# A change to a kernel

A Trainium2 kernel in raw Bass. Each change is traced through the code before it is run; then its result is given, and at the end why.

## The inputs

From the reference program:

~~~python
D_MODEL = 2048
BATCH = 1
SEQ = 512
DEPTH = 1
HEAD_DIM = 64
N_HEADS_A = 16
N_HEADS_B = 16
N_KV_B = 2
REP_B = N_HEADS_B // N_KV_B
D_A = N_HEADS_A * HEAD_DIM
D_B = N_HEADS_B * HEAD_DIM
D_KV_B = N_KV_B * HEAD_DIM
D_MIX = D_A + D_B
IN_COLS = 3 * D_A + D_B + 2 * D_KV_B
N_ALIBI = N_HEADS_A + N_HEADS_B
DILATED_CFG = ((128, 1), (512, 4), (2048, 16))
SWA_WINDOW = 128
BLK = 128
D_FF = -(-(8 * D_MODEL) // (3 * 256)) * 256
EPS = 1e-6
kernel_name = "hybrid_dilated_swa_sink_alibi"
_drawn_inputs = setup_inputs
def setup_inputs(seed: int = 0) -> dict:
    key = jax.random.key(seed)
    ks = jax.random.split(key, 12)
    f32 = jnp.float32
    x = jax.random.normal(ks[0], (BATCH, SEQ, D_MODEL), f32)
    attn_norm = 1.0 + 0.05 * jax.random.normal(ks[1], (DEPTH, D_MODEL), f32)
    w_in = jax.random.normal(ks[2], (DEPTH, D_MODEL, IN_COLS), f32) * D_MODEL ** -0.5
    sinks = 0.5 * jax.random.normal(ks[3], (DEPTH, N_HEADS_B), f32)
    out_norm_a = 1.0 + 0.05 * jax.random.normal(ks[4], (DEPTH, D_A), f32)
    out_norm_b = 1.0 + 0.05 * jax.random.normal(ks[5], (DEPTH, D_B), f32)
    w_out = jax.random.normal(ks[6], (DEPTH, D_MIX, D_MODEL), f32) * D_MIX ** -0.5
    ffn_norm = 1.0 + 0.05 * jax.random.normal(ks[7], (DEPTH, D_MODEL), f32)
    w_gate = jax.random.normal(ks[8], (DEPTH, D_MODEL, D_FF), f32) * D_MODEL ** -0.5
    w_up = jax.random.normal(ks[9], (DEPTH, D_MODEL, D_FF), f32) * D_MODEL ** -0.5
    w_down = jax.random.normal(ks[10], (DEPTH, D_FF, D_MODEL), f32) * D_FF ** -0.5
    final_norm = 1.0 + 0.05 * jax.random.normal(ks[11], (D_MODEL,), f32)
    return {"x": x, "attn_norm": attn_norm, "w_in": w_in, "sinks": sinks,
            "out_norm_a": out_norm_a, "out_norm_b": out_norm_b, "w_out": w_out,
            "ffn_norm": ffn_norm, "w_gate": w_gate, "w_up": w_up, "w_down": w_down,
            "final_norm": final_norm}
def setup_inputs(seed=0):
    import zlib
    import numpy as np
    out = dict(_drawn_inputs(seed))
    spreads = {}
    factors = {}
    for name, (base, spread) in spreads.items():
        noise = np.random.default_rng([zlib.crc32(name.encode()), seed]).standard_normal(out[name].shape)
        drawn = base * np.exp(spread * noise) if base else spread * noise
        out[name] = __import__('jax').numpy.asarray(drawn.astype(out[name].dtype))
    for name, factor in factors.items():
        out[name] = (out[name] * factor).astype(out[name].dtype)
    return out
~~~

## The kernel

This version passes the check below. Parts that the changes do not touch are left out, as marked.

~~~python
import numpy as np
import concourse.bass as bass
from concourse import mybir
from concourse.alu_op_type import AluOpType as ALU
ACT = mybir.ActivationFunctionType
AX_X = mybir.AxisListType.X
F32 = mybir.dt.float32
F32R = mybir.dt.float32r
BYTES = 4
P = 128
SEQ = 512
D = 2048
DH = 64
HEADS = 16
D_A = HEADS * DH
D_KV = 2 * DH
IN_COLS = 3 * D_A + D_A + 2 * D_KV
FF = 5632
EPS = 1e-6
NT = SEQ // P
KD = D // P
NC = D // SEQ
PAIRS = HEADS // 2
RING = 4
AHEAD = RING - 1
UNIT = 512
WINDOW = 128
BIG = 1.0e30
FLOOR = 3.0e38
U_KVB = 0
U_PAIR = 8
U_OUT = U_PAIR + 16 * PAIRS
U_DOWN = U_OUT + 64
TILES = FF // P
CHUNK = 8
CHUNKS = (TILES - 4) // CHUNK
U_LAST = U_DOWN + 4 * CHUNK * CHUNKS
G_MIX = 8
G_DOWN = G_MIX + NC
TAKEN_MIX = 4 * G_DOWN
TAKEN_DOWN = TAKEN_MIX + 16 * CHUNKS
DOUBLES = KD // 4
QUAD = 7
HALF = SEQ // 2
RING_T = 3
ALL_T = DOUBLES * TILES
FIRST = [(0, 0), (0, 1), (0, 2), (1, 0), (1, 1), (1, 2), (0, 3), (1, 3)]
MIX_PLACE = (1, 3, 2, 0)
LOOP_G = 6
BANK_Q, BANK_K, BANK_V = 0, 1, 4
BANK_S = (2, 3)
BANK_PT, BANK_O = 5, 7
BANK_G = (0, 4, 6, 1)
BANK_X = (2, 3, 5, 7)
BANK_SET = (BANK_G, BANK_X)
X_PARTS = ((0, 1), (1, 2), (2, 3), (3, 4), (4, 5), (5, 6), (6, 8), (8, 10), (10, 12), (12, 14), (14, 16))
X_ORDER = ("x0", "w0", "x1", "x2", "x3", "w1", "x4", "x5", "w2", "x6", "w3", "x7", "x8", "w4", "x9", "w5", "x10", "w6", "w7")
HEAD_START = (("h", 0), ("w", 0), ("h", 1), ("h", 2), ("h", 3), ("w", 1), ("h", 4), ("h", 5), ("w", 2), ("h", 6), ("h", 7),
              ("w", 3), ("h", 8), ("h", 9), ("w", 4), ("h", 10), ("h", 11), ("l", 0), ("w", 5), ("h", 12), ("h", 13), ("w", 6), ("h", 14),
              ("h", 15), ("l", 1), ("w", 7), ("w", 8), ("l", 2), ("r", 0), ("w", 9), ("l", 3), ("r", 1), ("w", 10), ("r", 2))
CB_KB, CB_VB = 32, 33
BANK_KB, BANK_VB = 2, 3
WARM = 12
FIRST_SQ = NT
LAST = [(t, n) for n in range(NC) for t in (0, 1)] + [(t, n) for t in (2, 3) for n in range(NC)]
LAST_BANK = (0, 4, 6, 1, 2, 3, 5, 7)
PRODUCTS = [(1, 6, 0, 0), (4, 0, 0, 1), (0, 4, 1, 0), (6, 3, 1, 1), (2, 5, 2, 0), (3, 1, 2, 1), (5, 2, 3, 0)]
BOTH, CROSS, OTHER, SPREAD = 0, 1, 2, 3
SEVEN = [(0, 4, 4), (6, 3, 5), (5, 2, 6), (2, 5, 1), (3, 1, 2), (1, 6, 0), (4, 0, 3)]
SEVEN_BANK = (0, 4, 6, 1, 2, 3, 5)
WIDE_ORDER = ((("both", 0, QUAD), ("low", 0, QUAD)), (("low", 0, QUAD), ("both", 0, QUAD)),
              (("both", 0, QUAD), ("low", 0, QUAD)), (("low", 0, 4), ("both", 0, QUAD), ("low", 4, QUAD)))
POSTS = 5
BANK_R2 = 7
SPREAD_T = 25
S_A = [(3, 2, 0, 0, 512, 768), (2, 3, 0, 0, 384, 384), (0, 3, 384, 0, 128, 0), (1, 2, 0, 0, 256, 128)]
S_B = [(0, 2, 0, 0, 128, 0), (1, 2, 128, 0, 256, 128), (2, 3, 0, 128, 256, 384), (3, 3, 256, 256, 256, 640)]
E_A = {b: (e, k0) for b, _, _, k0, _, e in S_A}
E_B = {b: (e, k0) for b, _, _, k0, _, e in S_B}
PT_A = [[(0, (0, 1, 2, 3), 0)], [(1, (1, 2, 3), 0), (3, (3,), 384)], [(2, (2, 3), 0)]]
PT_B = [[(0, (0, 1), 0), (1, (1, 2), 256)], [(2, (2, 3), 0), (3, (3,), 256)]]
ROUNDS = 10
HEAD = [("A", 0, 0), ("A", 1, 3), ("B", 0, 6), ("B", 1, 8)]
def build(nc, x, x_turned, gain_cols, w_in, sinks, w_out, w_gu, w_down, final_norm, c_dist, c_lnm, c_band, c_slope, c_ident, x_mid, gu_mid, out):
    spot = [(nc.sbuf_base + 63) // 64 * 64]
    def sb(name, shape, dt=F32, at=None):
        place = spot[0] if at is None else at
        size = int(np.prod(shape[1:])) * BYTES
        t = nc.alloc_sbuf_tensor_at(name, shape, dt, offset=place)
        if at is None:
            spot[0] = place + (size + 31) // 32 * 32
        assert place + size <= nc.sbuf_usable_end, name
        ends[name] = place + size
        return t
    ends = {}
    ident = sb("ident", [P, P])
    ones = sb("ones", [P, P])
    gains = sb("gains", [P, 2 * KD + 2 * PAIRS])
    sink = sb("sink", [P, HEADS])
    neg_sink = sb("neg_sink", [P, HEADS])
    slope = sb("slope", [P, 2 * HEADS])
    half = sb("half", [P, 8])
    tick = sb("tick", [P, 20])
    sums = sb("sums", [P, NT, NC])
    total = sb("total", [P, NT])
    mean = sb("mean", [P, 8])
    inv = sb("inv", [P, 8])
    neg_gain = sb("neg_gain", [P, KD])
    r2_sign = sb("r2_sign", [P, NT])
    place_w = spot[0]
    spot[0] += 1024
    raw = sb("raw", [P, RING, UNIT])
    w_hi = sb("w_hi", [P, RING, UNIT], F32R)
    w_lo = sb("w_lo", [P, RING, UNIT], F32R)
    place_x = spot[0]
    h_hi = sb("h_hi", [P, KD, SEQ], F32R)
    place_y = spot[0]
    h_lo = sb("h_lo", [P, KD, SEQ], F32R)
    place_o = spot[0]
    o_t = sb("o_t", [P, 2 * PAIRS, SEQ])
    place_g = spot[0]
    act_hi = sb("act_hi", [P, 4, SEQ], F32R)
    act_lo = sb("act_lo", [P, 4, SEQ], F32R)
    kb_all = sb("kb_all", [P, SEQ], at=place_g)
    vb_all = sb("vb_all", [P, NT, P], at=place_g + 2048)
    x_first = sb("x_first", [P, KD, SEQ], at=place_o)
    place_att = spot[0]
# ... lines 128 to 149 left out
    T_SIZE, RAW_SIZE, S_SIZE = 14336, 9216, 7168
# ... lines 151 to 174 left out
    junk_last = sb("junk_last", [P, SEQ], at=place_x)
# ... lines 176 to 180 left out
    down_hi = sb("down_hi", [P, CHUNK, SEQ], F32R, at=place_s)
    down_lo = sb("down_lo", [P, CHUNK, SEQ], F32R, at=place_s + 16384)
    x_res = sb("x_res", [P, NT, D], at=place_s + 32768)
    g_fin = sb("g_fin", [P, D], at=place_att)
    o_fin = sb("o_fin", [P, NC, SEQ], at=place_att + 8192)
    last_hi = sb("last_hi", [P, 12, SEQ], F32R, at=place_att + 16384)
    last_lo = sb("last_lo", [P, 12, SEQ], F32R, at=place_att + 40960)
    bank = [nc.alloc_psum_tensor(f"bank{i}", [P, 512], F32) for i in range(8)]
    def sem(name):
        return nc.alloc_semaphore(name)
# ... lines 191 to 197 left out
    sq_done, total_done, mean_done, inv_done = sem("sq_done"), sem("total_done"), sem("mean_done"), sem("inv_done")
# ... lines 199 to 213 left out
    grp_ready, grp_taken, y_done = sem("grp_ready"), sem("grp_taken"), sem("y_done")
# ... lines 215 to 226 left out
    scaled, stored = sem("scaled"), sem("stored")
    last_ready, gained, scaled_act = sem("last_ready"), sem("gained"), sem("scaled_act")
    w_out2 = w_out[0]
    w_down2 = w_down[0]
    x2, out2 = x[0], out[0]
    G_ATTN, G_FFN, G_OUT = 0, KD, 2 * KD
    block = nc.Block()
    block.__enter__()
    def col_in(kind, p):
        return {"q": 0, "k": PAIRS, "v": 2 * PAIRS, "qb": 3 * PAIRS}[kind] + p
    def ahead(v4, s):
        return (v4, AHEAD) if s == 0 else (v4 + 1, s - 1)
    def x_part(k):
        return next(i for i, (k0, k1) in enumerate(X_PARTS) if k0 <= k < k1)
    def mix_bank(n, q):
        return bank[BANK_SET[n % 2][q]]
    def last_weights(n, k):
        if n == 0:
            return w_hi[:, k, :], w_lo[:, k, :]
        return last_hi[:, 4 * n + k - 4, :], last_lo[:, 4 * n + k - 4, :]
    def mix_act(k):
        return (act_hi[:, k, :], act_lo[:, k, :]) if k < 4 else (act2_hi[:, k - 4, :], act2_lo[:, k - 4, :])
    def with_bank(blocks, i):
        return max(j for j, b in enumerate(blocks) if b[1] == blocks[i][1]) + 1
    def wait_group(eng, group, t, last_unit):
        if t < NT - 1:
            eng.wait_ge(grp_ready, 3 * group + t + 1)
        else:
            eng.wait_ge(w_used, last_unit + 1)
    def place_of(i, j):
        return FIRST[j] if isinstance(i, int) and i == 0 and j < 8 else (LOOP_G * i + j // DOUBLES, j % DOUBLES)
    def used_by(i, gj):
        return (7, 8)[gj] if isinstance(i, int) and i == 0 and gj < 2 else 4 * (LOOP_G * i + gj) + 4
    def taken_by(i, gj):
        g = LOOP_G * i + gj
        return 4 * (g + 1) if isinstance(g, int) and g < 2 else 14 * g - 6
    def half_banks(gj, which):
        return bank[BANK_SET[gj % 2][which]][:, :].rearrange("p (a c) -> p a c", c=HALF)
    def double_loads(r, g, d):
        four = t_raw[r][:, :, :, :].rearrange("p a q c -> p (a q c)")
        for i, at in ((0, 0), (1, 7 * HALF)):
            yield (four[:, at:at + SEQ], w_gu[bass.ds(g, 1), d, i, :, :].rearrange("o p c -> (o p) c"))
    @block.sync
    def _(sp):
        def load(u4, s, src, first=False):
            if not first:
                sp.wait_ge(w_lo_done, 4 * u4 - 3 + s)
            sp.dma_start(raw[:, s, :], src).then_inc(raw_loaded[s], 16)
        def tall(cb, j):
            return w_in[bass.ds(cb, 1), j, :, :].rearrange("o p c -> (o p) c")
# ... lines 277 to 295 left out
        def load_double(i, j):
            r = j % RING_T
            g, d = place_of(i, j)
            loads = list(double_loads(r, g, d))
            sp.wait_ge(t_lo_done, 24 * i + j - 2)
            for dst, src in loads:
                sp.dma_start(dst, src).then_inc(t_loaded[r], 16)
        sp.wait_ge(w_lo_done, U_DOWN)
        for dst, src in double_loads(2, 0, 2):
            sp.dma_start(dst, src).then_inc(t_loaded[2], 16)
        for j in range(3, 8):
            load_double(0, j)
# ... lines 308 to 310 left out
        def load_gu(i, k):
            src = gu_mid[bass.ds(8 * i + k, 1), :, :].rearrange("o p c -> p (o c)")
            if isinstance(i, int) and i < 2:
                sp.wait_ge(gu_stored, 16 * (8 * i + k + 1))
            if not (isinstance(i, int) and i == 0):
                sp.wait_ge(act_lo_done, 16 + 8 * (i - 1) + k + 1)
            sp.dma_start(gu_s[k][:, :, :].rearrange("p a c -> p (a c)"), src).then_inc(gu_loaded[k], 16)
        def load_down(i, s):
            n, k = s // 8, s % 8
            load(U_DOWN // 4 + 8 * i + s // 4, s % 4, w_down2[bass.ds(i * 1024 + P * k, P), 512 * n:512 * (n + 1)])
        sp.wait_ge(rbc_ready, 2)
        load_gu(0, 0)
        sp.wait_ge(t_lo_done, ALL_T - 2)
        for s in range(4):
            load_down(0, s)
        for k in (1, 2):
            sp.wait_ge(t_lo_done, ALL_T - 1)
            load_gu(0, k)
        for k in (3, 4):
            sp.wait_ge(t_lo_done, ALL_T)
            load_gu(0, k)
        for s in range(4, 32):
            load_down(0, s)
            if 4 <= s < 7:
                sp.wait_ge(t_used, ALL_T)
                load_gu(0, s + 1)
            if s in (8, 11, 18, 25):
                n = (8, 11, 18, 25).index(s)
                sp.wait_ge(x_spilled[n], 16)
                sp.dma_start(x_res[:, :, 512 * n:512 * (n + 1)],
                             x_mid[:, 512 * n:512 * (n + 1)].rearrange("(t p) c -> p t c", p=P)).then_inc(x_back[n], 16)
            if 16 <= s < 24:
                load_gu(1, s - 16)
        sp.wait_ge(gu_stored, 16 * TILES)
        with sp.Fori(1, CHUNKS - 1) as i:
            for s in range(32):
                load_down(i, s)
                if 8 <= s < 16:
                    load_gu(i + 1, s - 8)
        for s in range(32):
            load_down(CHUNKS - 1, s)
            if 8 <= s < 12:
                load_gu(CHUNKS, s - 8)
        for n in range(NC):
            for k in range(4):
                load(U_LAST // 4 + n, k, w_down2[FF - 512 + P * k:FF - 512 + P * (k + 1), 512 * n:512 * (n + 1)])
        for t in range(NT - 1):
            sp.wait_ge(scaled, t + 1)
            sp.dma_start(out2[P * t:P * (t + 1), :], x_res[:, t, :]).then_inc(stored, 16)
        sp.wait_ge(scaled, NT)
        sp.dma_start(out2[P * (NT - 1):SEQ, 0:D // 2], x_res[:, NT - 1, 0:D // 2]).then_inc(stored, 16)
        sp.wait_ge(stored, 16 * (NT + 1))
    @block.tensor
    def _(pe):
        def three(out_ap, st_hi, st_lo, mv_hi, mv_lo, start, stop):
            nc.tensor.matmul(out_ap, st_hi, mv_hi, start=start, stop=False, skip_group_check=True)
            nc.tensor.matmul(out_ap, st_lo, mv_hi, start=False, stop=False, skip_group_check=True)
            return nc.tensor.matmul(out_ap, st_hi, mv_lo, start=False, stop=stop, skip_group_check=True)
        def turn_mix(n):
            pe.wait_ge(grp_taken, 4 * (G_MIX + n) + 4)
            for q in range(NT):
                b = mix_bank(n, q)
                for t in range(NT):
                    mm = nc.tensor.transpose(b[:, P * t:P * (t + 1)], x_mix[n][:, t, P * q:P * (q + 1)], ident[:, :])
                mm.then_inc(xt_ready, 1)
        def spread_r(wide, count, b):
            pe.wait_ge(wide_done, count)
            for t in range(NT):
                mm = nc.tensor.matmul(bank[b][:, P * t:P * (t + 1)], wide[:, t, :], ident[:, :], start=True, stop=True)
            mm.then_inc(rbc_ready, 1)
        def tall_unit(u4, j, b, hh, hl):
            pe.wait_ge(w_lo_done, 4 * u4 + j + 1)
            for k in range(4):
                ws = slice(P * k, P * (k + 1))
                mm = three(bank[b][:, :], w_hi[:, j, ws], w_lo[:, j, ws], hh[:, 4 * j + k, :], hl[:, 4 * j + k, :],
                           j == 0 and k == 0, j == 3 and k == 3)
            mm.then_inc(w_used, 1)
        def first_unit(m):
            j = m // 2
            pe.wait_ge(w_lo_done, m + 1)
            for k in range(4):
                ws = slice(P * k, P * (k + 1))
                if m % 2 == 0:
                    pe.wait_ge(xt_lo_done, 4 * j + k + 1)
                mm = three(bank[(BANK_KB, BANK_VB)[m % 2]][:, :], w_hi[:, m % 4, ws], w_lo[:, m % 4, ws],
                           h_hi[:, 4 * j + k, :], h_lo[:, 4 * j + k, :], j == 0 and k == 0, j == 3 and k == 3)
            mm.then_inc(w_used, 1)
        def wide_products(t, b, ah, al, k, slot, first, last):
            ts = slice(P * t, P * (t + 1))
            nc.tensor.matmul(b[:, :], ah[:, ts], w_hi[:, slot, :], start=first, stop=False, skip_group_check=True)
            nc.tensor.matmul(b[:, :], ah[:, ts], w_lo[:, slot, :], start=False, stop=False, skip_group_check=True)
            return nc.tensor.matmul(b[:, :], al[:, ts], w_hi[:, slot, :], start=False, stop=last, skip_group_check=True)
        def out_unit(g, s):
# ... lines 404 to 407 left out
            for t in range(NT):
                if k == 0 and g + n > 0:
                    pe.wait_ge(grp_taken, 16 * g + 4 * n + t - 3)
                elif k == 0:
                    pe.wait_ge(acc_taken, 2 + 4 * PAIRS if BANK_G[t] == BANK_K else 1 + 4 * PAIRS)
# ... lines 413 to 416 left out
        def mix_unit(n, k):
# ... lines 418 to 421 left out
            for t in range(NT):
                if k == 0 and n == 0:
                    pe.wait_ge(grp_taken, 4 * (G_MIX - 1) + t + 1)
                elif k == 0 and n > 1:
                    pe.wait_ge(s_raw_done, 10 * (n - 1))
# ... lines 427 to 467 left out
        def down_unit(i, s):
            n, k = s // 8, s % 8
            group = G_DOWN + 4 * i + n
            pe.wait_ge(w_lo_done, U_DOWN + 32 * i + s + 1)
            if n == 0:
                pe.wait_ge(act_lo_done, 16 + 8 * i + k + 1)
            for t in range(NT):
                if k == 0 and isinstance(i, int) and i == 0 and n == 0:
                    pe.wait_ge(bank_taken, taken_by(0, TILES - 2) + 2 * (t + 1))
                elif k == 0 and isinstance(i, int) and i == 0 and n == 1:
                    pe.wait_ge(bank_taken, taken_by(0, TILES - 1))
                elif k == 0:
                    pe.wait_ge(grp_taken, 4 * group + t - 7)
                mm = wide_products(t, mix_bank(n, t), down_hi[:, k, :], down_lo[:, k, :], k, k % 4, k == 0, k == 7)
                if k == 7 and t < NT - 1:
                    mm.then_inc(grp_ready, 1)
            mm.then_inc(w_used, 1)
        def scores(a, h, blocks):
            kind, odd, _ = HEAD[h]
            q, kh, kl = q_both[kind][odd], k_both[kind][odd], k_lo[kind][odd]
            for b, bk, c0, k0, keys, _ in blocks:
                qs, ks, s = slice(P * b, P * (b + 1)), slice(k0, k0 + keys), bank[bk][:, c0:c0 + keys]
                nc.tensor.matmul(s, q[:, qs], kh[:, ks], start=True, stop=False, skip_group_check=True)
                nc.tensor.matmul(s, q[:, qs], kl[:, ks], start=False, stop=True,
                                 skip_group_check=True).then_inc(s_ready, 1)
# ... lines 493 to 521 left out
        def turn_v():
            for t in range(NT):
                mm = nc.tensor.transpose(bank[BANK_O][:, P * t:P * (t + 1)], proj[0][:, P * t:P * (t + 1)], ident[:, :])
            return mm
# ... lines 526 to 638 left out
        pe.wait_ge(s_raw_done, 30)
        for j in range(ALL_T):
            g, d = place_of(0, j)
            if g < 2:
                pe.wait_ge(s_lo_done, 2 * d + 2)
            if g < 2:
                double(j)
            else:
                double_wide(j)
            if j == 0:
                turn_mix(NC - 1)
            if j == SPREAD_T:
                pe.wait_ge(bank_taken, 8)
                spread_r(r2_wide, 2, BANK_R2)
        for s in range(32):
            down_unit(0, s)
        with pe.Fori(1, CHUNKS) as i:
            for s in range(32):
                down_unit(i, s)
        for m, (t, n) in enumerate(LAST):
            if m % 2 and m < 8:
                continue
            todo = [(m, t), (m + 1, t + 1)] if m < 8 else [(m, t)]
            for k in range(4):
                if m < 8:
                    pe.wait_ge(w_lo_done, U_LAST + 4 * n + k + 1)
                if m == 0:
                    pe.wait_ge(act_lo_done, 16 + CHUNK * CHUNKS + k + 1)
                for mi, ti in todo:
                    if k == 0 and mi < 8:
                        pe.wait_ge(grp_taken, TAKEN_DOWN - 7 + mi if mi < 4 else TAKEN_DOWN)
                    elif k == 0:
                        pe.wait_ge(grp_taken, TAKEN_DOWN + mi - 7)
                    b, ts = bank[LAST_BANK[mi % 8]], slice(P * ti, P * (ti + 1))
                    wh, wl = last_weights(n, k)
                    mm = three(b[:, :], down_hi[:, k, ts], down_lo[:, k, ts], wh, wl, k == 0, k == 3)
                    if k == 3:
                        mm.then_inc(last_ready, 1)
    @block.scalar
    def _(act):
        def split(u4, s, wait_slot=True):
            act.wait_ge(raw_loaded[s], 16 * (u4 + 1))
            if wait_slot:
                act.wait_ge(w_used, 4 * u4 + s - 3)
            nc.scalar.activation(w_hi[:, s, :], raw[:, s, :], ACT.Copy).then_inc(w_hi_done, 1)
        def x_high(k):
            act.wait_ge(x_loaded[x_part(k)], 16)
            nc.scalar.activation(h_hi[:, k, :], x_first[:, k, :], ACT.Copy,
                                 scale=gains[:, G_ATTN + k:G_ATTN + k + 1]).then_inc(xt_hi_done, 1)
        def x_square(src, n, out_ap, before):
            for t in range(NT):
                if before + 4 * n + t > 0:
                    act.wait_ge(sq_done, before + 4 * n + t)
                nc.scalar.activation(out_ap, src[:, t, :], ACT.Square,
                                     accum_out=sums[:, t, n:n + 1]).then_inc(sq_done, 1)
        def q_high(kind, src, count, done):
            act.wait_ge(acc_taken, count)
            for h in range(2):
                own = slice(DH * h, DH * (h + 1))
                nc.scalar.activation(q_both[kind][h][own, :], src[own, :], ACT.Copy).then_inc(done, 1)
        def k_high(count, swap):
            act.wait_ge(acc_taken, count)
            for h in range(2):
                own, to = slice(DH * h, DH * (h + 1)), 1 - h if swap else h
                nc.scalar.activation(k_both["A"][h][DH * to:DH * (to + 1), :], proj[1][own, :],
                                     ACT.Copy).then_inc(ka_hi_done, 1)
        def exps(a, h, blocks, i0):
            kind = HEAD[h][0]
            if i0 == 0 and not (isinstance(a, int) and a == 0 and h < 2):
                act.wait_ge(pt_ready, ROUNDS * a + (-2, 0, 3, 6)[h])
            for i, (b, bk, c0, _, keys, e) in enumerate(blocks):
# ... lines 710 to 714 left out
                nc.scalar.activation(probs[h % 2][:, e:e + keys], bank[bk][:, c0:c0 + keys], ACT.Exp,
                                     bias=low[:, col], scale=-1.0, accum_out=den[:, col]).then_inc(exp_done, 1)
            if kind == "B":
                nc.scalar.activation(sink_exp[:, 4 * h - 8:4 * h - 4], low[:, 4 * h:4 * h + 4], ACT.Exp,
                                     bias=sink[:, bass.ds(2 * a + h - 2, 1)], scale=1.0).then_inc(sink_done, 1)
        def pt_high(a, h, r):
            kind, _, r0 = HEAD[h]
            n = P * sum(len(q) for _, q, _ in (PT_A if kind == "A" else PT_B)[r])
            act.wait_ge(pt_ready, ROUNDS * a + r0 + r + 1)
            if not (isinstance(a, int) and a == 0 and r0 + r < 2):
                act.wait_ge(pv_done, ROUNDS * a + r0 + r - 1)
            nc.scalar.activation(pt_hi[:, (r0 + r) % 2, 0:n], bank[BANK_PT][:, 0:n], ACT.Copy).then_inc(pt_hi_done, 1)
        def o_lower(a, h):
            odd = HEAD[h][1]
            own, other = slice(DH * odd, DH * (odd + 1)), slice(DH * (1 - odd), DH * (2 - odd))
            act.wait_ge(pv_done, ROUNDS * a + (3, 6, 8, 10)[h])
            if not (isinstance(a, int) and a == 0 and h < 2):
                act.wait_ge(o_taken, 4 * a + h - 1)
            nc.scalar.activation(o_low[own, :], bank[BANK_O][other, :], ACT.Copy).then_inc(o_low_done, 1)
        def o_square(a, j):
            act.wait_ge(o_taken, 4 * a + 2 * j + 2)
            if not (isinstance(a, int) and a == 0 and j == 0):
                act.wait_ge(sq_added, 2 * a + j)
            nc.scalar.activation(squares[:, :], o_t[:, bass.ds(PAIRS * j + a, 1), :].rearrange("p o c -> p (o c)"),
                                 ACT.Square).then_inc(o_sq_done, 1)
        def kv_high(kv):
            own = slice(DH * kv, DH * (kv + 1))
# ... lines 742 to 745 left out
            for h in range(2):
                nc.scalar.activation(k_both["B"][0][DH * h:DH * (h + 1), :], kb_all[own, :], ACT.Copy).then_inc(kb_hi_done, 1)
            if kv == 0:
                act.wait_ge(vbt_ready, 1)
                nc.scalar.activation(vb_all[:, :, :].rearrange("p t c -> p (t c)"), bank[BANK_O][:, :],
                                     ACT.Copy).then_inc(vb_all_done, 1)
                act.wait_ge(vb_all_done, 1)
            else:
                act.wait_ge(pv_done, ROUNDS * 4)
            for h in range(2):
                nc.scalar.activation(v_both["B"][:, :, 3 * h, :], vb_all[:, :, own], ACT.Copy).then_inc(vb_hi_done, 1)
        def attend(s, a):
            if s == 0 and not (isinstance(a, int) and a == 0):
# ... lines 759 to 795 left out
        def pair(p, a):
            for s in range(16):
                split(*ahead(U_PAIR // 4 + 4 * p + s // 4, s % 4))
                attend(s, a)
                if s == 1:
                    q_high("B", proj[1], 4 * p + 2, qb_hi_done)
                if s == 5:
                    act.wait_ge(s_ready, 16 * a + 8)
                    q_high("A", proj[0], 4 * p + 3, qa_hi_done)
                if s in (9, 10):
                    k_high(4 * p + 4, s == 10)
        def square_row(t):
            act.wait_ge(row_loaded[t], 16)
            nc.scalar.activation(x_row[t][:, :], x_row[t][:, :], ACT.Square, accum_out=sums[:, t, 0:1]).then_inc(sq_done, 1)
        def pair_0():
            for s in range(16):
                split(*ahead(U_PAIR // 4 + s // 4, s % 4))
                if s == 0:
                    square_row(3)
                if s == 10:
                    kv_high(0)
                if s == 11:
                    q_high("A", proj[0], 3, qa_hi_done)
                if s in (13, 14):
                    k_high(4, s == 14)
# ... lines 821 to 842 left out
        def act_high(g, k):
            act.wait_ge(o_taken, (14, 30, 16, 32)[g])
            if g == 3:
                act.wait_ge(ssq_ready, 1)
            dst = act_hi if g < 3 else act2_hi
            nc.scalar.activation(dst[:, k, :], o_t[:, 4 * g + k, :], ACT.Copy,
                                 scale=gains[:, G_OUT + 4 * g + k:G_OUT + 4 * g + k + 1]).then_inc(act_hi_done, 1)
        def s_high(j):
            act.wait_ge(s_sum_done, 3 * (j + 1))
            nc.scalar.activation(s_hi[j], s_raws[j == 5][:, 2:9, :], ACT.Copy).then_inc(s_hi_done, 1)
# ... lines 853 to 867 left out
        def spill_mix(n):
            act.wait_ge(grp_taken, 4 * (G_MIX + n) + 4)
            act.dma_start(x_mid[:, 512 * n:512 * (n + 1)].rearrange("(t p) c -> p t c", p=P), x_mix[n][:, :, :]).then_inc(x_spilled[n], 16)
        def t_high(i, j):
            r = j % RING_T
            act.wait_ge(t_sum_done, 2 * (24 * i + j) + 2)
            if not (isinstance(i, int) and i == 0 and j < RING_T):
                act.wait_ge(t_used, 24 * i + j - 2)
            nc.scalar.activation(t_hi[r][:, :, :, :].rearrange("p a q c -> p (a q c)"),
                                 t_raw[r][:, 1:8, :, :].rearrange("p a q c -> p (a q c)"), ACT.Copy).then_inc(t_hi_done, 1)
        def slots_free(i, gj, stored_too):
            g = LOOP_G * i + gj
            act.wait_ge(post_done, POSTS * g)
            if stored_too:
                act.wait_ge(gu_stored, 16 * g)
        def take_halves(gj):
            act.wait_ge(t_used, used_by(0, gj))
            if gj == 0:
                act.wait_ge(s_sum_done, 3 * 8)
            else:
                act.wait_ge(x_spilled[NC - 1], 16)
                act.wait_ge(sq_done, FIRST_SQ + 16)
            for which, slots in ((BOTH, slice(0, 4, 3)), (CROSS, slice(4, 6)), (OTHER, slice(1, 3)), (SPREAD, slice(6, 7))):
                b = half_banks(gj, which)
                if which == SPREAD:
                    b = b[:, 0:1, :]
                nc.scalar.activation((part, part_low)[gj][:, slots, :], b, ACT.Copy).then_inc(bank_taken, 1)
# ... lines 895 to 937 left out
        for n in range(NC):
            for k in range(8):
# ... lines 940 to 963 left out
                if n == 3 and k == 2:
                    act.wait_ge(x_spilled[2], 16)
                    act.wait_ge(xt_ready, 12)
                    act.wait_ge(sq_done, FIRST_SQ + 12)
                    for dst, src in double_loads(1, 0, 1):
                        act.dma_start(dst, src).then_inc(t_loaded[1], 16)
# ... lines 970 to 987 left out
        def six_groups(i):
            for j in range(8, 32):
# ... lines 990 to 997 left out
                if first and j == SPREAD_T + 3:
                    act.wait_ge(rbc_ready, 2)
                    nc.scalar.activation(r2_bc[:, :], bank[BANK_R2][:, :], ACT.Copy).then_inc(rbc_done, 1)
        six_groups(0)
        with act.Fori(1, 7) as i:
            six_groups(i)
        def silu(i, k):
            act.wait_ge(gs_done, 8 * i + k + 1)
            nc.scalar.activation(gu_s[k][:, 0, :], gu_s[k][:, 0, :], ACT.Silu).then_inc(silu_done, 1)
        def down_high(i, k):
            act.wait_ge(act_done, 8 * i + k + 1)
            if isinstance(i, int) and i == 0:
                act.wait_ge(t_used, ALL_T - 2)
            else:
                act.wait_ge(w_used, U_DOWN + 32 * (i - 1) + 24 + k + 1)
            nc.scalar.activation(down_hi[:, k, :], gu_s[k][:, 0, :], ACT.Copy).then_inc(act_hi_done, 1)
        def ahead_down(i, s):
            split(U_DOWN // 4 + 8 * i + (s + AHEAD) // 4, (s + AHEAD) % 4)
        def down(i, next_tiles):
            first = isinstance(i, int) and i == 0
            for s in range(32):
# ... lines 1019 to 1029 left out
                if first and s == 10:
                    act.dma_start(g_fin[:, :], final_norm.partition_broadcast(P)).then_inc(gfin_loaded, 16)
        act.wait_ge(t_used, ALL_T - 2)
        silu(0, 0)
# ... lines 1034 to 1041 left out
        silu(0, 2)
        silu(0, 3)
        down(0, CHUNK)
        with act.Fori(1, CHUNKS - 1) as i:
            down(i, CHUNK)
        down(CHUNKS - 1, 4)
        def squares_of(m0, count):
            for m in range(m0, m0 + count):
                t, n = LAST[m]
                act.wait_ge(grp_taken, TAKEN_DOWN + m + 1)
                act.wait_ge(sq_done, FIRST_SQ + 16 + m)
                nc.scalar.activation(junk_last[:, :], x_res[:, t, 512 * n:512 * (n + 1)], ACT.Square,
                                     accum_out=sums[:, t, n:n + 1]).then_inc(sq_done, 1)
        split(U_LAST // 4, AHEAD)
        done = 0
        for j in range(4, 16):
            act.wait_ge(raw_loaded[j % 4], 16 * (U_LAST // 4 + j // 4 + 1))
            nc.scalar.activation(last_hi[:, j - 4, :], raw[:, j % 4, :], ACT.Copy).then_inc(w_hi_done, 1)
            if j in (9, 13):
                squares_of(done, 2)
                done += 2
        squares_of(done, 16 - done)
        act.wait_ge(inv_done, 7)
        act.wait_ge(gained, NC)
        nc.scalar.activation(x_res[:, NT - 1, D // 2:D], o_fin[:, 2:4, :].rearrange("p a c -> p (a c)"), ACT.Copy,
                             scale=inv[:, NT - 1:NT]).then_inc(scaled_act, 1)
        act.wait_ge(scaled_act, 1)
        act.dma_start(out2[P * (NT - 1):SEQ, D // 2:D], x_res[:, NT - 1, D // 2:D]).then_inc(stored, 16)
    @block.vector
    def _(dve):
        def split(u4, s):
            dve.wait_ge(w_hi_done, 4 * u4 + s + 1)
            nc.vector.tensor_tensor(w_lo[:, s, :], raw[:, s, :], w_hi[:, s, :].bitcast(F32), ALU.subtract).then_inc(w_lo_done, 1)
        def x_low(k):
            dve.wait_ge(xt_hi_done, k + 1)
            nc.vector.scalar_tensor_tensor(h_lo[:, k, :], x_first[:, k, :], gains[:, G_ATTN + k:G_ATTN + k + 1],
                                           h_hi[:, k, :].bitcast(F32), ALU.mult, ALU.subtract).then_inc(xt_lo_done, 1)
        def low_half(dst, src, hi, q, count, done):
            dve.wait_ge(q, count)
            nc.vector.tensor_tensor(dst, src, hi.bitcast(F32), ALU.subtract).then_inc(done, 1)
        def q_low(kind, src, q, count, done):
            dve.wait_ge(q, count)
            for h in range(2):
                own, other = slice(DH * h, DH * (h + 1)), slice(DH * (1 - h), DH * (2 - h))
                b = q_both[kind][h]
                nc.vector.tensor_tensor(b[other, :], src[own, :], b[own, :].bitcast(F32), ALU.subtract).then_inc(done, 1)
        def row_means(count):
            dve.wait_ge(sq_done, FIRST_SQ + 16 * (count - 1))
            nc.vector.tensor_reduce(total[:, :], sums[:, :, 0:1 if count == 1 else NC], AX_X, ALU.add).then_inc(total_done, 1)
            dve.wait_ge(total_done, count)
            nc.vector.tensor_scalar(mean[:, 0:NT], total[:, :], 1.0 / D, EPS, ALU.mult, ALU.add).then_inc(mean_done, 1)
        def widen_r(wide, scale):
            for t in range(NT):
                ins = nc.vector.tensor_scalar(wide[:, t, :], ones[:, :], scale[:, t:t + 1], None, ALU.mult)
            ins.then_inc(wide_done, 1)
        def take(dst, b, factor, used):
            dve.wait_ge(w_used, used)
            nc.vector.scalar_tensor_tensor(dst, bank[b][:, :], factor, r_bc[:, :], ALU.mult, ALU.mult).then_inc(acc_taken, 1)
        def set_bias(a, h):
            kind, odd, _ = HEAD[h]
            col = slope[:, bass.ds((0 if kind == "A" else HEADS) + 2 * a + odd, 1)]
            if kind == "A":
                nc.vector.scalar_tensor_tensor(bias[:, :], dist[:, :], col, lnm[:, :], ALU.mult, ALU.subtract).then_inc(bias_done, 1)
            else:
                nc.vector.tensor_scalar(bias[:, 0:2 * P], band[:, :], col, None, ALU.mult).then_inc(bias_done, 1)
        def lows(a, h, blocks, i0):
            kind = HEAD[h][0]
# ... lines 1109 to 1121 left out
        def denominators(a, h):
            four = slice(4 * h, 4 * h + 4)
            dve.wait_ge(exp_done, 16 * a + 4 * h + 4)
            if h >= 2:
                dve.wait_ge(sink_done, 2 * a + h - 1)
                nc.vector.tensor_tensor(den[:, four], den[:, four], sink_exp[:, 4 * h - 8:4 * h - 4], ALU.add).then_inc(den_done, 1)
                dve.wait_ge(den_done, 2 * a + h - 1)
            nc.vector.reciprocal(inv_den[:, four], den[:, four]).then_inc(inv_den_done, 1)
        def pt_low(a, h, r):
            kind, _, r0 = HEAD[h]
            n = P * sum(len(q) for _, q, _ in (PT_A if kind == "A" else PT_B)[r])
            buf = (r0 + r) % 2
            low_half(pt_lo[:, buf, 0:n], bank[BANK_PT][:, 0:n], pt_hi[:, buf, 0:n], pt_hi_done, ROUNDS * a + r0 + r + 1, pt_lo_done)
        def take_o(a, h):
            odd = HEAD[h][1]
            own = slice(DH * odd, DH * (odd + 1))
            dve.wait_ge(o_low_done, 4 * a + h + 1)
            nc.vector.tensor_tensor(o_t[own, bass.ds(PAIRS * (h // 2) + a, 1), :].rearrange("p o c -> p (o c)"),
                                    bank[BANK_O][own, :], o_low[own, :], ALU.add).then_inc(o_taken, 1)
        def kv_low(kv):
            own, other = slice(DH * kv, DH * (kv + 1)), slice(DH * (1 - kv), DH * (2 - kv))
            low_half(k_lo["B"][kv][own, :], kb_all[own, :], k_both["B"][0][own, :], kb_hi_done, 2 * kv + 2, kb_lo_done)
            dve.wait_ge(kb_lo_done, 2 * kv + 1)
            nc.vector.tensor_copy(k_lo["B"][1 - kv][other, :], k_lo["B"][kv][own, :].bitcast(F32)).then_inc(kb_lo_done, 1)
            for h in range(2):
                low_half(v_both["B"][:, :, 1 + h, :], vb_all[:, :, own], v_both["B"][:, :, 3 * h, :], vb_hi_done, 2 * kv + h + 1, vb_lo_done)
# ... lines 1148 to 1192 left out
        def k_lower(p):
            for h in range(2):
                own = slice(DH * h, DH * (h + 1))
                low_half(k_lo["A"][h][own, :], proj[1][own, :], k_both["A"][h][own, :], ka_hi_done,
                         4 * p + h + 1, ka_lo_done)
# ... lines 1198 to 1268 left out
        def act_low(g, k):
            dst, hi = (act_lo, act_hi) if g < 3 else (act2_lo, act2_hi)
            dve.wait_ge(act_hi_done, 4 * g + k + 1)
            nc.vector.scalar_tensor_tensor(dst[:, k, :], o_t[:, 4 * g + k, :],
                                           gains[:, G_OUT + 4 * g + k:G_OUT + 4 * g + k + 1],
                                           hi[:, k, :].bitcast(F32), ALU.mult, ALU.subtract).then_inc(act_lo_done, 1)
        def add_out(g, n):
            for t in range(NT):
                wait_group(dve, 4 * g + n, t, U_OUT + 16 * g + 4 * n + 3)
                b, yt = bank[BANK_G[t]][:, :], y_a[:, t, 512 * n:512 * (n + 1)]
                if g == 0:
                    nc.vector.tensor_copy(yt, b).then_inc(grp_taken, 1)
                else:
                    nc.vector.tensor_tensor(yt, b, yt, ALU.add).then_inc(grp_taken, 1)
        def add_mix(n):
            for t in range(NT):
                wait_group(dve, G_MIX + n, t, U_OUT + 32 + 8 * n + 7)
                xt = x_mix[n][:, t, :]
                nc.vector.scalar_tensor_tensor(xt, mix_bank(n, t)[:, :], inv[:, 4 + t:5 + t], xt, ALU.mult, ALU.add).then_inc(grp_taken, 1)
        def add_a(n):
            dve.wait_ge(inv_done, 2)
            dve.wait_ge(x_again[n], 16)
            dve.wait_ge(grp_taken, 16 + 4 * n + NT)
            for t in range(NT):
                xt = x_mix[n][:, t, :]
                nc.vector.scalar_tensor_tensor(xt, y_a[:, t, 512 * n:512 * (n + 1)], inv[:, t:t + 1], xt,
                                               ALU.mult, ALU.add).then_inc(y_done, 1)
        def s_sums(j):
            dve.wait_ge(s_raw_done, 5 * (j + 1))
            nc.vector.tensor_tensor(s_raws[j == 5][:, 3:5, :], s_raws[j == 5][:, 1:9:7, :], s_raws[j == 5][:, 0:1, :].broadcast_to([P, 2, HALF]), ALU.add).then_inc(s_sum_done, 1)
            nc.vector.tensor_tensor(s_raws[j == 5][:, 5:7, :], s_raws[j == 5][:, 7:9, :], s_raws[j == 5][:, 0:2, :], ALU.subtract).then_inc(s_sum_done, 1)
            dve.wait_ge(s_sum_done, 3 * j + 2)
            nc.vector.scalar_tensor_tensor(s_raws[j == 5][:, 7, :], s_raws[j == 5][:, 8, :], -1.0, s_raws[j == 5][:, 7, :], ALU.mult, ALU.subtract).then_inc(s_sum_done, 1)
        def s_low(j):
            dve.wait_ge(s_hi_done, j + 1)
            nc.vector.tensor_tensor(s_lo[j], s_raws[j == 5][:, 2:9, :], s_hi[j].bitcast(F32), ALU.subtract).then_inc(s_lo_done, 1)
        def t_sums(i, j):
            r = j % RING_T
            x = t_raw[r][:, :, :, :].rearrange("p a q c -> p a (q c)")
            dve.wait_ge(t_loaded[r], 32 * (8 * i + j // RING_T + 1))
            nc.vector.tensor_tensor(x[:, 2:6, :].rearrange("p (a b) c -> p a b c", b=2),
                                    x[:, 0:9:8, :].unsqueeze(2).broadcast_to([P, 2, 2, HALF]),
                                    x[:, 1:8:6, :].unsqueeze(1).broadcast_to([P, 2, 2, HALF]), ALU.add).then_inc(t_sum_done, 1)
            nc.vector.tensor_tensor(x[:, 6, :], x[:, 7, :], x[:, 1, :], ALU.subtract).then_inc(t_sum_done, 1)
        def t_low(i, j):
            r = j % RING_T
            dve.wait_ge(t_hi_done, 24 * i + j + 1)
            nc.vector.tensor_tensor(t_lo[r][:, :, :, :].rearrange("p a q c -> p (a q c)"),
                                    t_raw[r][:, 1:8, :, :].rearrange("p a q c -> p (a q c)"),
                                    t_hi[r][:, :, :, :].rearrange("p a q c -> p (a q c)").bitcast(F32), ALU.subtract).then_inc(t_lo_done, 1)
# ... lines 1319 to 1425 left out
        def gate_scaled(i, k):
            dve.wait_ge(gu_loaded[k], 16 * (i + 1))
            nc.vector.tensor_tensor(gu_s[k][:, 0, :], gu_s[k][:, 0, :], r2_bc[:, :], ALU.mult).then_inc(gs_done, 1)
        def gate_times_up(i, k):
            dve.wait_ge(silu_done, 8 * i + k + 1)
            nc.vector.tensor_tensor(gu_s[k][:, 0, :], gu_s[k][:, 0, :], gu_s[k][:, 1, :], ALU.mult).then_inc(act_done, 1)
        def down_low(i, k):
            low_half(down_lo[:, k, :], gu_s[k][:, 0, :], down_hi[:, k, :], act_hi_done, 16 + 8 * i + k + 1, act_lo_done)
        def ahead_down(i, s):
            split(U_DOWN // 4 + 8 * i + (s + AHEAD) // 4, (s + AHEAD) % 4)
        def add_down(i, n, t):
            cols = slice(512 * n, 512 * (n + 1))
            if isinstance(i, int) and i == 0:
                dve.wait_ge(x_back[n], 16)
            wait_group(dve, G_DOWN + 4 * i + n, t, U_DOWN + 32 * i + 8 * n + 7)
            nc.vector.scalar_tensor_tensor(x_res[:, t, cols], mix_bank(n, t)[:, :], r2_sign[:, t:t + 1], x_res[:, t, cols],
                                           ALU.mult, ALU.add).then_inc(grp_taken, 1)
        def down(i, next_tiles):
            first = isinstance(i, int) and i == 0
# ... lines 1445 to 1487 left out
        dve.wait_ge(gfin_loaded, 16)
        def add_last(m):
            t, n = LAST[m]
            cols = slice(512 * n, 512 * (n + 1))
            dve.wait_ge(last_ready, m + 1)
            nc.vector.scalar_tensor_tensor(x_res[:, t, cols], bank[LAST_BANK[m % 8]][:, :], r2_sign[:, t:t + 1], x_res[:, t, cols],
                                           ALU.mult, ALU.add).then_inc(grp_taken, 1)
            if t == NT - 1:
                dve.wait_ge(grp_taken, TAKEN_DOWN + m + 1)
                nc.vector.tensor_tensor(o_fin[:, n, :], x_res[:, t, cols], g_fin[:, cols], ALU.mult).then_inc(gained, 1)
        def finish_mean(t, squares_done):
            dve.wait_ge(sq_done, FIRST_SQ + 16 + squares_done)
            nc.vector.tensor_reduce(total[:, t:t + 1], sums[:, t, :], AX_X, ALU.add).then_inc(total_done, 1)
            dve.wait_ge(total_done, 3 + t)
            nc.vector.tensor_scalar(mean[:, t:t + 1], total[:, t:t + 1], 1.0 / D, EPS, ALU.mult, ALU.add).then_inc(mean_done, 1)
        def finish_rows(t):
            dve.wait_ge(inv_done, 4 + t)
            nc.vector.scalar_tensor_tensor(x_res[:, t, :], x_res[:, t, :], inv[:, t:t + 1], g_fin[:, :],
                                           ALU.mult, ALU.mult).then_inc(scaled, 1)
        m = 0
        for j in range(4, 16):
            dve.wait_ge(w_hi_done, U_LAST + j + 1)
            nc.vector.tensor_tensor(last_lo[:, j - 4, :], raw[:, j % 4, :], last_hi[:, j - 4, :].bitcast(F32), ALU.subtract).then_inc(w_lo_done, 1)
            if j in (7, 11, 15):
                add_last(m)
                add_last(m + 1)
                m += 2
        add_last(6)
        add_last(7)
        finish_mean(0, 8)
        finish_mean(1, 8)
        add_last(8)
        add_last(9)
        finish_rows(0)
        add_last(10)
        add_last(11)
        finish_rows(1)
        finish_mean(2, 12)
        add_last(12)
        finish_rows(2)
        for m in range(13, 16):
            add_last(m)
        finish_mean(3, 16)
        dve.wait_ge(inv_done, 7)
        dve.wait_ge(gained, NC)
        nc.vector.tensor_scalar(x_res[:, NT - 1, 0:D // 2], o_fin[:, 0:2, :].rearrange("p a c -> p (a c)"),
                                inv[:, NT - 1:NT], None, ALU.mult).then_inc(scaled, 1)
    @block.gpsimd
    def _(pool):
        def invert(count, cols):
            pool.wait_ge(mean_done, count)
            nc.gpsimd.tensor_tensor(inv[:, cols], mean[:, cols], half[:, cols], ALU.pow).then_inc(inv_done, 1)
        def scale_rows(a, h):
            pool.wait_ge(inv_den_done, 4 * a + h + 1)
            nc.gpsimd.tensor_tensor(tick[:, 16 + h:17 + h], half[:, 0:1], half[:, 0:1], ALU.add)
            for b, _, _, _, keys, e in (S_A if HEAD[h][0] == "A" else S_B):
                row = probs[h % 2][:, e:e + keys]
                nc.gpsimd.tensor_scalar(row, row, inv_den[:, 4 * h + b:4 * h + b + 1], 1.0, ALU.mult, ALU.mult).then_inc(p_ready, 1)
        def add_squares(a, j):
            s = sq_sum["AB"[j]][:, :]
            pool.wait_ge(o_sq_done, 2 * a + j + 1)
            nc.gpsimd.tensor_tensor(s, s, squares[:, :], ALU.add).then_inc(sq_added, 1)
        def attend(a):
            if not (isinstance(a, int) and a == 0):
                add_squares(a - 1, 1)
            scale_rows(a, 0)
            scale_rows(a, 1)
            scale_rows(a, 2)
            scale_rows(a, 3)
            add_squares(a, 0)
        nc.gpsimd.memset(ones[:, :], 1.0).then_inc(ones_done, 1)
        nc.gpsimd.memset(half[:, :], -0.5).then_inc(ones_done, 1)
        for kind in "AB":
            nc.gpsimd.memset(sq_sum[kind][:, :], 0.0).then_inc(zero_done, 1)
        pool.wait_ge(ones_done, 2)
        pool.wait_ge(zero_done, 2)
        pool.wait_ge(row_loaded[NT - 1], 16)
        nc.gpsimd.dma_start(ident[:, :], c_ident).then_inc(ident_loaded, 16)
        for dst, src in ((dist, c_dist), (lnm, c_lnm), (band, c_band), (slope, c_slope), (sink, sinks[0, :].partition_broadcast(P))):
            nc.gpsimd.dma_start(dst[:, :], src).then_inc(consts_loaded, 16)
        invert(1, slice(0, NT))
        attend(0)
        with pool.Fori(1, PAIRS) as a:
            attend(a)
        add_squares(PAIRS - 1, 1)
        invert(2, slice(0, 2 * NT))
        def store_gu(g):
            pool.wait_ge(post_done, POSTS * (g + 1))
            z = part_low if g == 1 else part
            nc.gpsimd.dma_start(gu_mid[g, :, :], z[:, 0:4, :].rearrange("p a c -> p (a c)")).then_inc(gu_stored, 16)
        for g in range(TILES):
            store_gu(g)
            if g == 1:
                invert(3, slice(0, NT))
        for t in range(NT):
            invert(4 + t, slice(t, t + 1))
    block.__exit__(None, None, None)
def constants():
# ... lines 1586 to 1594 left out
    slope = np.tile(np.concatenate([s[0::2], s[1::2]])[None, :], (P, 1)).astype(np.float32)
    return {"c_dist": dist, "c_lnm": lnm, "c_band": band, "c_slope": np.ascontiguousarray(slope),
            "c_ident": np.eye(P, dtype=np.float32)}
INPUTS = ["x", "sinks", "w_out", "w_down", "final_norm"]
def laid_out(inputs):
    x, w_in = np.asarray(inputs["x"]), np.asarray(inputs["w_in"])
    cols = [np.asarray(inputs[name])[0].reshape(-1, P).T for name in ("attn_norm", "ffn_norm", "out_norm_a", "out_norm_b")]
    w_in = w_in[0].reshape(4, 4, P, IN_COLS // P, P).transpose(3, 0, 2, 1, 4).reshape(IN_COLS // P, 4, P, 4 * P)
    w_gu = np.stack([np.asarray(inputs[name])[0].reshape(DOUBLES, 4, P, TILES, P) for name in ("w_gate", "w_up")])
    w_gu = w_gu.transpose(4, 1, 0, 3, 2, 5).reshape(TILES, DOUBLES, 2, P, 4 * P)
    return {"w_gu": np.ascontiguousarray(w_gu), "x_turned": np.ascontiguousarray(x[0].T), "gain_cols": np.ascontiguousarray(np.concatenate(cols, axis=1)),
            "w_in": np.ascontiguousarray(w_in)}
def kernel(**inputs):
# ... lines 1608 to 1614 left out
    for name, a in given.items():
        arrays[f"in_{name}"] = a
        args[name] = nc.dram_tensor(f"in_{name}", a.shape, mybir.dt.from_np(a.dtype), kind="ExternalInput").ap()
    args["x_mid"] = nc.dram_tensor("x_mid", (SEQ, D), F32, kind="Internal").ap()
    args["gu_mid"] = nc.dram_tensor("gu_mid", (TILES, P, 2 * SEQ), F32, kind="Internal").ap()
    args["out"] = nc.dram_tensor("out_x", (1, SEQ, D), F32, kind="ExternalOutput").ap()
# ... lines 1621 to 1624 left out
~~~

## The check

Each version is built for the chip and then run in the instruction-level simulator with its race detector on. The run must end, and the outputs must be finite and agree with the reference within bounds. A version can fail by a data race, a semaphore race, a deadlock, NaN or inf, wrong values, a read of memory that it has not written, or a refusal by the build. The simulator fills memory that was never written with NaN and refuses most reads of bytes that still belong to an earlier tile. The race detector takes semaphore waits and drains, with what follows from them, as order. Queue order serves between TensorE's matmuls and transposes, except in the row-tile case below; on another engine it does not order a compute instruction's write after an earlier compute instruction's read, whatever the distance. It also counts as data races, when nothing orders them, two engines on one PSUM bank and 32-partition quadrant, reads included; two matmuls from different row tiles of one tiling mode into one bank and quadrant; and two Pool instructions in which different Q7 cores both read or both write the same 16 partitions, the cores being counted from each operand's start partition. A wait on an engine's compute instruction covers its earlier compute instructions. Most reads of SBUF or PSUM bytes last written under another tensor's name are refused, padding included.

## Change 1, to the kernel above

~~~diff
--- before.py
+++ after.py
@@ -61,6 +61,7 @@
 CB_KB, CB_VB = 32, 33
 BANK_KB, BANK_VB = 2, 3
 WARM = 12
+DVE_COLS = 1280
 FIRST_SQ = NT
 LAST = [(t, n) for n in range(NC) for t in (0, 1)] + [(t, n) for t in (2, 3) for n in range(NC)]
 LAST_BANK = (0, 4, 6, 1, 2, 3, 5, 7)
@@ -103,6 +104,7 @@
     tick = sb("tick", [P, 20])
     sums = sb("sums", [P, NT, NC])
     total = sb("total", [P, NT])
+    tail = sb("tail", [P, 2])
     mean = sb("mean", [P, 8])
     inv = sb("inv", [P, 8])
     neg_gain = sb("neg_gain", [P, KD])
@@ -358,7 +360,7 @@
             sp.wait_ge(scaled, t + 1)
             sp.dma_start(out2[P * t:P * (t + 1), :], x_res[:, t, :]).then_inc(stored, 16)
         sp.wait_ge(scaled, NT)
-        sp.dma_start(out2[P * (NT - 1):SEQ, 0:D // 2], x_res[:, NT - 1, 0:D // 2]).then_inc(stored, 16)
+        sp.dma_start(out2[P * (NT - 1):SEQ, 0:DVE_COLS], x_res[:, NT - 1, 0:DVE_COLS]).then_inc(stored, 16)
         sp.wait_ge(stored, 16 * (NT + 1))
     @block.tensor
     def _(pe):
@@ -657,6 +659,16 @@
                 down_unit(i, s)
         for m, (t, n) in enumerate(LAST):
             if m % 2 and m < 8:
+                continue
+            if m == 15:
+                pe.wait_ge(grp_taken, TAKEN_DOWN + m - 7)
+                for half_cols in (slice(0, HALF), slice(HALF, SEQ)):
+                    for k in range(4):
+                        wh, wl = last_weights(n, k)
+                        ts = slice(P * t, P * (t + 1))
+                        mm = three(bank[LAST_BANK[m % 8]][:, half_cols], down_hi[:, k, ts], down_lo[:, k, ts],
+                                   wh[:, half_cols], wl[:, half_cols], k == 0 and half_cols.start == 0, k == 3)
+                    mm.then_inc(last_ready, 1)
                 continue
             todo = [(m, t), (m + 1, t + 1)] if m < 8 else [(m, t)]
             for k in range(4):
@@ -1060,13 +1072,18 @@
             if j in (9, 13):
                 squares_of(done, 2)
                 done += 2
-        squares_of(done, 16 - done)
+        squares_of(done, 15 - done)
+        for i, to in enumerate((sums[:, NT - 1, NC - 1:NC], tail[:, 0:1])):
+            c0 = D - SEQ + HALF * i
+            act.wait_ge(grp_taken, TAKEN_DOWN + 16 + i)
+            act.wait_ge(sq_done, FIRST_SQ + 31 + i)
+            nc.scalar.activation(junk_last[:, 0:HALF], x_res[:, NT - 1, c0:c0 + HALF], ACT.Square, accum_out=to).then_inc(sq_done, 1)
         act.wait_ge(inv_done, 7)
-        act.wait_ge(gained, NC)
-        nc.scalar.activation(x_res[:, NT - 1, D // 2:D], o_fin[:, 2:4, :].rearrange("p a c -> p (a c)"), ACT.Copy,
+        act.wait_ge(gained, NC + 1)
+        nc.scalar.activation(x_res[:, NT - 1, DVE_COLS:D], o_fin[:, :, :].rearrange("p a c -> p (a c)")[:, DVE_COLS:D], ACT.Copy,
                              scale=inv[:, NT - 1:NT]).then_inc(scaled_act, 1)
         act.wait_ge(scaled_act, 1)
-        act.dma_start(out2[P * (NT - 1):SEQ, D // 2:D], x_res[:, NT - 1, D // 2:D]).then_inc(stored, 16)
+        act.dma_start(out2[P * (NT - 1):SEQ, DVE_COLS:D], x_res[:, NT - 1, DVE_COLS:D]).then_inc(stored, 16)
     @block.vector
     def _(dve):
         def split(u4, s):
@@ -1525,12 +1542,28 @@
         finish_mean(2, 12)
         add_last(12)
         finish_rows(2)
-        for m in range(13, 16):
-            add_last(m)
-        finish_mean(3, 16)
+        def add_half(i):
+            c0 = D - SEQ + HALF * i
+            xt = x_res[:, NT - 1, c0:c0 + HALF]
+            dve.wait_ge(last_ready, 16 + i)
+            nc.vector.scalar_tensor_tensor(xt, bank[LAST_BANK[7]][:, HALF * i:HALF * (i + 1)], r2_sign[:, NT - 1:NT], xt,
+                                           ALU.mult, ALU.add).then_inc(grp_taken, 1)
+            dve.wait_ge(grp_taken, TAKEN_DOWN + 16 + i)
+            nc.vector.tensor_tensor(o_fin[:, NC - 1, HALF * i:HALF * (i + 1)], xt, g_fin[:, c0:c0 + HALF], ALU.mult).then_inc(gained, 1)
+        add_last(13)
+        add_last(14)
+        add_half(0)
+        dve.wait_ge(sq_done, FIRST_SQ + 32)
+        nc.vector.tensor_reduce(total[:, 3:4], sums[:, 3, :], AX_X, ALU.add).then_inc(total_done, 1)
+        dve.wait_ge(total_done, 6)
+        nc.vector.tensor_scalar(tail[:, 1:2], total[:, 3:4], 1.0 / D, EPS, ALU.mult, ALU.add).then_inc(total_done, 1)
+        add_half(1)
+        dve.wait_ge(total_done, 7)
+        dve.wait_ge(sq_done, FIRST_SQ + 33)
+        nc.vector.scalar_tensor_tensor(mean[:, 3:4], tail[:, 0:1], 1.0 / D, tail[:, 1:2], ALU.mult, ALU.add).then_inc(mean_done, 1)
         dve.wait_ge(inv_done, 7)
-        dve.wait_ge(gained, NC)
-        nc.vector.tensor_scalar(x_res[:, NT - 1, 0:D // 2], o_fin[:, 0:2, :].rearrange("p a c -> p (a c)"),
+        dve.wait_ge(gained, NC + 1)
+        nc.vector.tensor_scalar(x_res[:, NT - 1, 0:DVE_COLS], o_fin[:, :, :].rearrange("p a c -> p (a c)")[:, 0:DVE_COLS],
                                 inv[:, NT - 1:NT], None, ALU.mult).then_inc(scaled, 1)
     @block.gpsimd
     def _(pool):
~~~

### Trace

1. The diff, hunk by hunk.
   - Constants: `DVE_COLS = 1280`.
   - SBUF: new `tail` [P, 2], 8 bytes in a 32-byte slot.
   - Sync: the last row's store covers columns 0:1280 instead of 0:1024.
   - TensorE: entry m = 15 of `LAST` leaves the common path. It runs two column halves into `bank[LAST_BANK[7]]`, each ending in a `last_ready` increment.
   - ScalarE: `squares_of` stops at 15 entries. Two half squares follow, into `sums[:, 3, 3:4]` and `tail[:, 0:1]`. The `gained` wait becomes NC + 1, and the scaled copy and its store cover 1280:2048.
   - VectorE: m = 15 becomes `add_half(0)` and `add_half(1)`. The mean of row 3 is built in two steps through `tail[:, 1:2]`. The final multiply covers 0:1280.

2. `tail`: who writes each column before it is read? Column 1 is written by `nc.vector.tensor_scalar(tail[:, 1:2], ...)`, which raises `total_done`. Column 0 is written by ScalarE's `accum_out=to` at i = 1, which raises `sq_done`. The reader `scalar_tensor_tensor(mean[:, 3:4], tail[:, 0:1], 1.0 / D, tail[:, 1:2], ...)` waits on `total_done` 7 and `sq_done` FIRST_SQ + 33. Both columns are written under the name `tail`. The allocation moves later buffers by 32 bytes. The whole layout cannot be totalled because attention buffers are in omitted lines.

3. `total_done` and `sq_done` values. `row_means` brings `total_done` to 2, and `finish_mean(0)`, `(1)` and `(2)` bring it to 5. The new reduce makes 6 (waited as 6) and the `tail` write makes 7 (waited as 7). For `sq_done`, `squares_of` through m = 14 ends at FIRST_SQ + 16 + 15 = FIRST_SQ + 31, which is what half 0 waits for. Half 0 makes 32 and half 1 makes 33. VectorE waits for 32 before reducing `sums[:, 3, :]`, so column 3 holds the half sum by then. The value is (sum of columns 0:1792)/D + EPS plus tail/D, which equals the old mean.

4. `grp_taken` and `gained`. Entries m = 0 to 14 bring `grp_taken` to TAKEN_DOWN + 15, and the two halves make 16 and 17. ScalarE waits for TAKEN_DOWN + 16 + i, matching half i. `gained` rises for t = 3: m = 12, 13 and 14 give 3, the two halves give 5, and NC + 1 = 5. These counts agree.

5. The last row's stores. VectorE writes `x_res[:, 3, 0:1280]` once `gained` is 5 and `inv_done` is 7. Columns 1024:1280 were earlier read by ScalarE's square for n = 2, which `sq_done` FIRST_SQ + 33 covers on VectorE. ScalarE writes 1280:2048, disjoint from those. VectorE's reads of that range for `o_fin` are behind `gained` 5. Sync stores four pieces in all and ScalarE one, so `stored` reaches 16 * 5, the value waited for.

6. TensorE, numbers for m = 15. `LAST[15]` is (3, 3), since entries 8 to 11 are t = 2 and 12 to 15 are t = 3. The bank is `LAST_BANK[7]` = 7. `pe.wait_ge(grp_taken, TAKEN_DOWN + m - 7)` waits for TAKEN_DOWN + 8, so m = 7's contents of bank 7 have been taken. Half 0 writes columns 0:256, with start True at k = 0.

7. Does half 1, with start False throughout, add onto stale data? Half 0's first matmul has `start=True`. By the Trainium skill's PSUM page, such a matmul clears the written bits over the whole 2 KiB bank on the quadrants written. Columns 256:512 therefore have clear bits; half 1's first matmul overwrites and the later ones accumulate. The value is right in every one of the 256 columns.

8. `last_ready` order. Entries 0 to 14 give 15, half 0 makes 16, half 1 makes 17. `add_last(13)` waits for 14, `add_last(14)` for 15, `add_half(0)` for 16 and `add_half(1)` for 17. One engine increments it, so no other increment can meet these waits.

9. What does TensorE do between the two halves? Inside `for half_cols in (slice(0, HALF), slice(HALF, SEQ)):` the body holds the k loop and `mm.then_inc(last_ready, 1)`, with no wait. The only wait stands before that loop. After half 0's twelfth matmul, TensorE goes straight on to half 1's twelve matmuls, writing `bank[7][:, 256:512]` on all 128 partitions.

10. What does VectorE do at that moment? `add_half(0)` runs `dve.wait_ge(last_ready, 16 + i)` with i = 0, which is met by half 0's last matmul. It then reads `bank[LAST_BANK[7]][:, 0:256]` in `scalar_tensor_tensor`. That is bank 7, partitions 0 to 127, the bank and all four quadrants that half 1 is writing.

11. Does anything order that read against half 1? The read comes after increment 16. Half 1's increment 17 is waited for only in `add_half(1)`, after the read. The reverse would need TensorE to wait on the read's `grp_taken` TAKEN_DOWN + 16, and no such wait stands in the loop. Columns are disjoint, but the unit of conflict is the bank and quadrant: the PSUM page says TensorE writing and VectorE reading one bank and quadrant collide even at disjoint columns. The stated check counts two engines on one PSUM bank and quadrant as a data race. Before the change, m = 15 had a single increment after all writes of bank 7, so its reader was ordered after them.

12. Could the order come from timing, with half 1 done before VectorE reaches `add_half(0)`? VectorE may be late, having `add_last(14)` first, yet it still waits only for 16. Lateness is no semaphore order, so the pair stays unordered on any schedule.

13. Remaining places. `add_half(1)` waits for 17, after all of half 1, so its own read is ordered. VectorE's second `grp_taken` increment and ScalarE's half square touch `x_res` and `junk_last` only; `junk_last` rewrites are separated by the `sq_done` waits. Pool's `invert(7, ...)` still waits on `mean_done`, whose single increment for row 3 remains. Since the counts agree (steps 3, 4 and 8), a deadlock here would need a circular wait: VectorE waits for `sq_done` 32, which ScalarE gives after `grp_taken` + 16, already raised by `add_half(0)`; `add_half(1)` depends on TensorE alone. The chain moves forward.

14. Weighing. Counts, accumulation values and new buffer reads all close. One fault stays: half 1's matmuls into bank 7 against VectorE's read of half 0 in bank 7, which neither a semaphore nor a drain orders. It is met on every schedule, and nothing found precedes it. The forecast is a data race reported as a PSUM bank conflict between TensorE and VectorE in the last group.

Verdict before the run: it fails with a data race (chance of passing: 4 in 100).

### Result

The version failed with a data race.

~~~text
PsumBankConflict: PSUM bank conflict (core 0): DVE READ(bank7) and the earlier PE WRITE(bank7) both use PSUM bank 7, partitions 0-31, and nothing orders them: the earlier instruction is PE instruction #10476 and engine DVE is only synchronized with PE instructions through #10464.
Prior Instruction I-11064 :  PE Matmult out=[dt.float32@bank7_set+256:[[512, 128], [1, 256]]] in=[dt.float32r@last_lo_157_set+5888:[[6144, 128], [1, 256]], dt.float32r@down_hi_151_set+1920:[[4096, 128], [1, 128]]] start_tensor_calc=False stop_tensor_calc=True tile_size=(128, 128) tile_position=(0, 0)  update:S[last_ready]++1
Current Instruction I-16683 : DVE TensorScalarPtr wait:S[last_ready]>=16 out=[dt.float32@x_res_153_set+7680:[[8192, 128], [1, 256]]] in=[dt.float32@bank7_set:[[512, 128], [1, 256]], dt.float32@r2_sign_63_set+3:[[4, 128], [1, 1]], dt.float32@x_res_153_set+7680:[[8192, 128], [1, 256]]] op0=AluOpType.mult reverse0=False op1=AluOpType.add reverse1=False apply_transpose=False is_tensor_scalar_addr=False is_scalar_tensor_tensor=True is_tensor_tensor_scan=False negate_second_output=False  update:S[grp_taken]++1
~~~

## Trying a fix

Steps 9 to 11 found it: PE #10476, I-11064, is half 1's last matmul into `bank7_set+256`; DVE I-16683 is `add_half(0)`, waiting only for `last_ready` 16, synchronized through #10464. The halves need separate banks; `LAST_BANK[0]` is free once `add_last(8)` raises `grp_taken` to TAKEN_DOWN + 9.

~~~diff
--- before.py
+++ after.py
@@ -662,11 +662,11 @@
                 continue
             if m == 15:
-                pe.wait_ge(grp_taken, TAKEN_DOWN + m - 7)
-                for half_cols in (slice(0, HALF), slice(HALF, SEQ)):
+                for h, half_cols in enumerate((slice(0, HALF), slice(HALF, SEQ))):
+                    pe.wait_ge(grp_taken, TAKEN_DOWN + m + h - 7)
                     for k in range(4):
                         wh, wl = last_weights(n, k)
                         ts = slice(P * t, P * (t + 1))
-                        mm = three(bank[LAST_BANK[m % 8]][:, half_cols], down_hi[:, k, ts], down_lo[:, k, ts],
-                                   wh[:, half_cols], wl[:, half_cols], k == 0 and half_cols.start == 0, k == 3)
+                        mm = three(bank[LAST_BANK[(m + h) % 8]][:, half_cols], down_hi[:, k, ts], down_lo[:, k, ts],
+                                   wh[:, half_cols], wl[:, half_cols], k == 0, k == 3)
                     mm.then_inc(last_ready, 1)
                 continue
@@ -1547,5 +1547,5 @@
             xt = x_res[:, NT - 1, c0:c0 + HALF]
             dve.wait_ge(last_ready, 16 + i)
-            nc.vector.scalar_tensor_tensor(xt, bank[LAST_BANK[7]][:, HALF * i:HALF * (i + 1)], r2_sign[:, NT - 1:NT], xt,
+            nc.vector.scalar_tensor_tensor(xt, bank[LAST_BANK[(7 + i) % 8]][:, HALF * i:HALF * (i + 1)], r2_sign[:, NT - 1:NT], xt,
                                            ALU.mult, ALU.add).then_inc(grp_taken, 1)
             dve.wait_ge(grp_taken, TAKEN_DOWN + 16 + i)
~~~

Half 0 stays in bank 7 and half 1 goes to bank 0, so the read after `last_ready` 16 meets no later write of its bank. The wait for TAKEN_DOWN + 9 orders half 1 after entry 8's read, and of TensorE `add_last(8)` needs only `last_ready` 9, so no cycle forms. Half 1 now starts its own accumulation. Increment counts and SBUF space are unchanged. A fault hidden in the later tail steps is the remaining, small risk. Chance of passing: 91 in 100.

The patched version passed the check.

The run confirms that the patch cures the fault: the two halves no longer share a bank, and nothing else in the version fails the check, though it was not run on a chip. The reader of half 0 may still overlap half 1's matmuls, so the change keeps its aim. The one added order is half 1's wait for TAKEN_DOWN + 9, which guards the reuse of bank 0 and is needed.

## Why change 1 failed

The deciding rule is that two engines on one PSUM bank and 32-partition quadrant need an order between them, even at disjoint columns. It stands in the check and in the Trainium skill's PSUM page. Before the change, the one `last_ready` increment of m = 15, raised after all its matmuls, gave that order. On a chip the PSUM page reports that overlapping accesses raise `PSUM_COLLISION`, with wrong data for readers, so the failing version risks harm there (not run).

The trace in hindsight. The forecast was right. Steps 9 to 11 decided it and hold. Recounted: four k steps of three matmuls give twelve per half, which matches the distance between the two PE numbers of the message; `last_ready` 16 and 17, `grp_taken` TAKEN_DOWN + 16 and + 17, `gained` 5, `sq_done` FIRST_SQ + 33 and `total_done` 7 all hold. One clause of step 13 is false: ScalarE's half squares also write `sums[:, 3, 3:4]` and `tail[:, 0:1]` through `accum_out=to`, as step 1 says, so they do not touch `x_res` and `junk_last` only. The `sq_done` waits for FIRST_SQ + 32 and + 33 order those writes before VectorE's reads, and the verdict stands. The result agrees with step 12 that lateness gives no order. The buffer layout that step 2 left open fits, since the failing version was built and the patched version passed. Step 3's earlier `total_done` value of 2 rests on `row_means` calls in left-out lines; the patched version keeps those waits and passed.

To carry over. When one PSUM group is split into column halves so that a reader can start on the first, check that the second half's matmuls go to another bank or wait for that read; accesses of two engines to disjoint columns of one bank and quadrant still conflict when nothing orders them.
